# A change to a kernel

A Trainium2 kernel in raw Bass. Each change is traced through the code before it is run; then its result is given, and at the end why.

## The inputs

From the reference program:

~~~python
D_MODEL = 2048
BATCH = 1
SEQ = 256
DEPTH = 2
EPS = 1e-6
N_EVEN = (DEPTH + 1) // 2
N_ODD = DEPTH // 2
D_A = D_MODEL // 2
POOL_WINDOWS = (2, 4, 8, 16)
N_POOL_GROUPS = len(POOL_WINDOWS)
G_A = D_A // N_POOL_GROUPS
D_B = D_MODEL // 2
H_B = 4
DH_B = D_B // H_B
CHUNK = 128
D_IN_AB = D_A + 2 * D_B
D_MIX_AB = D_A + D_B
D_C = D_MODEL
CONV_K = 31
D_FF = ((8 * D_MODEL // 3 + 255) // 256) * 256
kernel_name = "hybrid_pool_sgu_conformer_block"
_drawn_inputs = setup_inputs
def setup_inputs(seed: int = 0) -> dict:
    key = jax.random.key(seed)
    ks = jax.random.split(key, 32)
    f32 = jnp.float32
    nrm = lambda k, shape, scale: (jax.random.normal(k, shape, f32) * scale).astype(f32)
    gain = lambda k, shape: 1.0 + 0.05 * jax.random.normal(k, shape, f32)
    bias = lambda k, shape: 0.02 * jax.random.normal(k, shape, f32)
    NE, NO, L = N_EVEN, N_ODD, DEPTH
    return {
        "x": jax.random.normal(ks[0], (BATCH, SEQ, D_MODEL), f32),
        "ab_norm_pre": gain(ks[1], (NE, D_MODEL)),
        "ab_w_in": nrm(ks[2], (NE, D_MODEL, D_IN_AB), D_MODEL ** -0.5),
        "a_w_group": nrm(ks[3], (NE, N_POOL_GROUPS, G_A, G_A), G_A ** -0.5),
        "a_scale": 0.5 + 0.1 * jax.random.normal(ks[4], (NE, D_A), f32),
        "b_ln_g": gain(ks[5], (NE, D_B)),
        "b_ln_b": bias(ks[6], (NE, D_B)),
        "b_w_s": nrm(ks[7], (NE, H_B, CHUNK, CHUNK), CHUNK ** -0.5),
        "b_b_s": gain(ks[8], (NE, H_B, CHUNK)),
        "ab_w_out": nrm(ks[9], (NE, D_MIX_AB, D_MODEL), D_MIX_AB ** -0.5),
        "ab_norm_post": gain(ks[10], (NE, D_MODEL)),
        "c_norm_pre": gain(ks[11], (NO, D_MODEL)),
        "c_w_pw1": nrm(ks[12], (NO, D_MODEL, 2 * D_C), D_MODEL ** -0.5),
        "c_b_pw1": bias(ks[13], (NO, 2 * D_C)),
        "c_w_dw": nrm(ks[14], (NO, CONV_K, D_C), CONV_K ** -0.5),
        "c_b_dw": bias(ks[15], (NO, D_C)),
        "c_ln_g": gain(ks[16], (NO, D_C)),
        "c_ln_b": bias(ks[17], (NO, D_C)),
        "c_w_pw2": nrm(ks[18], (NO, D_C, D_MODEL), D_C ** -0.5),
        "c_b_pw2": bias(ks[19], (NO, D_MODEL)),
        "c_norm_post": gain(ks[20], (NO, D_MODEL)),
        "f_norm_pre": gain(ks[21], (L, D_MODEL)),
        "f_w_gate": nrm(ks[22], (L, D_MODEL, D_FF), D_MODEL ** -0.5),
        "f_w_up": nrm(ks[23], (L, D_MODEL, D_FF), D_MODEL ** -0.5),
        "f_w_down": nrm(ks[24], (L, D_FF, D_MODEL), D_FF ** -0.5),
        "f_norm_post": gain(ks[25], (L, D_MODEL)),
    }
def setup_inputs(seed=0):
    import zlib
    import numpy as np
    out = dict(_drawn_inputs(seed))
    spreads = {}
    factors = {'b_ln_b': 5.994, 'c_b_pw1': 4.765, 'c_ln_b': 5.033, 'c_b_pw2': 3.196}
    for name, (base, spread) in spreads.items():
        noise = np.random.default_rng([zlib.crc32(name.encode()), seed]).standard_normal(out[name].shape)
        drawn = base * np.exp(spread * noise) if base else spread * noise
        out[name] = __import__('jax').numpy.asarray(drawn.astype(out[name].dtype))
    for name, factor in factors.items():
        out[name] = (out[name] * factor).astype(out[name].dtype)
    return out
~~~

## The kernel

This version passes the check below. Parts that the changes do not touch are left out, as marked.

~~~python
from contextlib import ExitStack
import concourse.bass as bass
import numpy as np
from concourse import mybir
F32 = mybir.dt.float32
F32R = mybir.dt.float32r
ALU = mybir.AluOpType
ACT = mybir.ActivationFunctionType
AX = mybir.AxisListType
P = 128
D = 2048
SEQ = 256
T = SEQ // P
KT = D // P
DA = D // 2
DFF = 5632
FT = DFF // P
WINDOWS = (2, 4, 8, 16)
HEADS = 4
TAPS = 31
PAD = TAPS - 1
EPS = 1e-6
UNIT = 1024
BANK = 512
FFC = DFF // BANK
CC = 256
CCH = D // CC
Q_V = 0
Q_CONST = 4
Q_A = 5
Q_U = 9
Q_OUT = 13
Q_F0 = Q_OUT + 8
Q_FF = FFC * KT // 4
Q_DOWN = 2 * FT // 4
Q_PW1 = Q_F0 + Q_FF + Q_DOWN
Q_PW2 = Q_PW1 + CCH * KT // 2 // 4
Q_F1 = Q_PW2 + 8
Q_END = Q_F1 + Q_FF + Q_DOWN
Y_LAST = [(Q_OUT + 3, Q_OUT + 7), (Q_F0 + Q_FF + FFC - 1, Q_PW1 - 1), (Q_PW2 + 3, Q_F1 - 1), (Q_F1 + Q_FF + FFC - 1, Q_END - 1)]
SQ_ORDER = [0, 1, 2, 3, 4, 5, CCH - 1, CCH - 2]
SQ_POOL = CCH - 2
Q_POOL0, Q_POOL1 = Q_PW1, Q_PW2 + 1
V_PRE = {"ab": 0, "f0": 16, "c": 32, "f1": 48}
V_ASCALE = 64
V_BA, V_BG, V_BDW, V_LNG, V_LNB = 72, 88, 104, 120, 136
V_ALL = 152
def hi_count(q, s):
    return q * 4 + (s + 1)
def used_count(q, s):
    before_consts = isinstance(q, int) and q < Q_CONST
    return (q if before_consts else q - 1) * 4 + (s + 1)
def lo_count(q, s, after_pool=False):
    return (q - (Q_POOL1 - Q_POOL0 if after_pool else 0)) * 4 + (s + 1)
def y_square(e, t, c):
    at = 2 * t + c if c < 2 else 2 + c + t * (6 if e == 1 else 2)
    return 8 + 16 * e + at
def x_square(b, t, c):
    if b == 0:
        return 4 * t + c
    return 8 + 16 * (b - 1) + (6 * (t + 1) + c if b == 2 else 8 + 4 * t + c)
def by_tile_halves(t, c):
    return 4 * (c // 2) + 2 * t + c % 2
def added(b, t, c):
    return 8 * (b - 1) + (4 * t + c if b % 2 == 0 else by_tile_halves(t, c)) + 1
def turned(b, t, c):
    return 8 * b + (2 * c + t if b == 0 else 4 * t + c if b == 2 else by_tile_halves(t, c)) + 1
def parted(b, t, c):
    return 8 * b + (2 * c + t if b == 0 else by_tile_halves(t, c)) + 1
def lo_pool_count(q, s):
    return (q - Q_POOL0) * 4 + (s + 1)
def trunk(nc, d_x, d_units, d_vecs, d_taps, d_ident, d_bs, d_lng, d_lnb, d_bpw2, d_post, d_out):
    with ExitStack() as ctx:
        sb = lambda name, shape, dt=F32: ctx.enter_context(nc.sbuf_tensor(name, shape, dt))
        sem = lambda name: ctx.enter_context(nc.semaphore(name))
        x = sb("x", [P, T, D])
        xT_hi = sb("xT_hi", [P, KT, SEQ], F32R)
        xT_lo = sb("xT_lo", [P, KT, SEQ], F32R)
        raw = sb("raw", [P, 4, UNIT])
        w_hi = sb("w_hi", [P, 4, UNIT], F32R)
        w_lo = sb("w_lo", [P, 4, UNIT], F32R)
        gpost = sb("gpost", [P, D])
        tok = sb("tok", [P, D])
        junk = sb("junk", [P, 2, BANK], mybir.dt.bfloat16)
        vecs = sb("vecs", [P, V_ALL])
        ident = sb("ident", [P, P])
        warm = sb("warm", [P, 1])
        ones = sb("ones", [P, P])
        rs_row = sb("rs_row", [P, 1, SEQ])
        pow_exp = sb("pow_exp", [P, 1])
# ... lines 91 to 95 left out
        x_rs = sb("x_rs", [P, T])
        rs_diag = tok[:, 0:T * P].rearrange("p (t n) -> p t n", n=P)
        acc = ctx.enter_context(nc.psum_tensor("acc", [P, 8, BANK], F32))
        with ExitStack() as m:
            mb = lambda name, shape, dt=F32: m.enter_context(nc.sbuf_tensor(name, shape, dt))
            mix_hi = mb("mix_hi", [P, KT, SEQ], F32R)
            mix_lo = mb("mix_lo", [P, KT, SEQ], F32R)
            vm = mb("vm", [P, D])
            vd_hi = mb("vd_hi", [P, D], F32R)
            vd_lo = mb("vd_lo", [P, D], F32R)
            c_hi = mb("c_hi", [P, 4, UNIT], F32R)
            c_lo = mb("c_lo", [P, 4, UNIT], F32R)
            bs = mb("bs", [P, HEADS, P])
            bn = mb("bn", [P, T, 12])
            mv = mb("mv", [P, T, 2])
            ln_var = mb("ln_var", [P, T])
            ln_rs = mb("ln_rs", [P, T])
        with ExitStack() as m:
            mb = lambda name, shape, dt=F32: m.enter_context(nc.sbuf_tensor(name, shape, dt))
            cT_hi = mb("cT_hi", [P, KT, SEQ], F32R)
            cT_lo = mb("cT_lo", [P, KT, SEQ], F32R)
            conv = mb("conv", [P, KT, SEQ])
            taps = mb("taps", [P, KT, TAPS])
            taps_now = mb("taps_now", [P, 2, TAPS])
            g_now = mb("g_now", [P, 2, PAD + SEQ])
            g_last = mb("g_last", [P, 2, PAD + SEQ])
            sig = mb("sig", [P, 2, 2, SEQ])
            lin = mb("lin", [P, 2, 2, SEQ])
            sq = mb("sq", [P, 2, 2, SEQ])
            prod = mb("prod", [P, 4, SEQ])
            conv_sum = mb("conv_sum", [P, 2, SEQ])
            sq_sum = mb("sq_sum", [P, 2, SEQ])
            one_mean = mb("one_mean", [P, 1])
            cst = mb("cst", [P, T, 2])
            cvar = mb("cvar", [P, T, 2])
            crs = mb("crs", [P, T])
            diag = mb("diag", [P, 2, SEQ])
        with ExitStack() as m:
            mb = lambda name, shape, dt=F32: m.enter_context(nc.sbuf_tensor(name, shape, dt))
            hT_hi = mb("hT_hi", [P, FT, SEQ], F32R)
            hT_lo = mb("hT_lo", [P, FT, SEQ], F32R)
        raw_landed = [sem(f"raw_landed{s}") for s in range(4)]
        x_landed = [[sem(f"x_landed{t}{h}") for h in range(2)] for t in range(T)]
        vecs_landed = sem("vecs_landed")
        ident_landed = sem("ident_landed")
        post_landed = sem("post_landed")
        bs_landed = sem("bs_landed")
        lngb_landed = sem("lngb_landed")
        taps_landed = sem("taps_landed")
        bpw2_landed = sem("bpw2_landed")
        out_stored = sem("out_stored")
        hi_ready = sem("hi_ready")
        lo_ready = sem("lo_ready")
        lo_ready_pool = sem("lo_ready_pool")
        units_used = sem("units_used")
        consts_set = sem("consts_set")
        w_s_masked = sem("w_s_masked")
        y0_ready = sem("y0_ready")
        squared = sem("squared")
        y_gained = sem("y_gained")
        y_var_ready = sem("y_var_ready")
        y_rs_ready = sem("y_rs_ready")
        x_ready = sem("x_ready")
        x_var_ready = sem("x_var_ready")
        x_rs_ready = sem("x_rs_ready")
        rs_diag_ready = sem("rs_diag_ready")
        rs_spread = sem("rs_spread")
        rs_row_ready = sem("rs_row_ready")
        x_turned = sem("x_turned")
        xT_hi_ready = sem("xT_hi_ready")
        xT_lo_ready = sem("xT_lo_ready")
        dve_step = sem("dve_step")
        in0_ready = sem("in0_ready")
        v_gelu = sem("v_gelu")
        v_var_ready = sem("v_var_ready")
        v_rs_ready = sem("v_rs_ready")
        v_normed = sem("v_normed")
        v_hi_ready = sem("v_hi_ready")
        v_lo_ready = sem("v_lo_ready")
        mixed_ready = sem("mixed_ready")
        mixed_kept = sem("mixed_kept")
# ... lines 177 to 198 left out
        conv_ready = sem("conv_ready")
        gate_ready = sem("gate_ready")
        conv_last_ready = sem("conv_last_ready")
        prod_ready = sem("prod_ready")
# ... lines 203 to 216 left out
        def y_bank(par, t, c):
            return 4 * (par if c >= 2 else 1 - par) + 2 * t + c % 2
        def turn_bank(b, par, t, c):
            return y_bank(par, t, c) if b else 4 + 2 * t + c % 2
        def wait_sum(eng, t, ready0, count0, q):
            if t == 0:
                eng.wait_ge(ready0, count0)
            else:
                eng.wait_ge(units_used, used_count(q, 3))
        def wait_y(eng, e, j, t):
            wait_sum(eng, t, y0_ready, 2 * e + j + 1, Y_LAST[e][j])
        def pairs(bank):
            return acc[:, bank, :].rearrange("p (k n) -> p k n", n=P)
        block = ctx.enter_context(nc.Block())
        @block.sync
        def _(sp):
            def load(q, s):
                sp.dma_start(raw[:, s, :], d_units[q * 4 + s]).then_inc(raw_landed[s], 16)
            def load_x(t, h):
                hs = slice(h * UNIT, (h + 1) * UNIT)
                sp.dma_start(x[:, t, hs], d_x[t * P:(t + 1) * P, hs]).then_inc(x_landed[t][h], 16)
# ... lines 238 to 250 left out
            with sp.Fori(Q_POOL0 + 1, Q_POOL1 + 1) as q:
                for s in range(4):
                    sp.wait_ge(lo_ready_pool, lo_pool_count(q - 1, s))
                    load(q, s)
            with sp.Fori(Q_POOL1 + 1, Q_END) as q:
# ... lines 256 to 258 left out
            for t in range(T):
                for c in range(4):
                    cs = slice(c * BANK, (c + 1) * BANK)
                    sp.wait_ge(x_ready, added(4, t, c))
                    sp.dma_start(d_out[t * P:(t + 1) * P, cs], x[:, t, cs]).then_inc(out_stored, 16)
            sp.wait_ge(out_stored, 16 * 4 * T)
        @block.gpsimd
        def _(pool):
            def inv_root(ready, count, out, var, done):
                pool.wait_ge(ready, count)
                nc.gpsimd.tensor_tensor(out, var, pow_exp[:].to_broadcast([P, out.shape[-1]]), ALU.pow).then_inc(done, 1)
            def load_post(e):
                if e:
                    pool.wait_ge(y_gained, 8 * e)
                pool.dma_start(gpost[:], d_post[e:e + 1, :].to_broadcast([P, D])).then_inc(post_landed, 16)
            def norm_in(b):
                for t in range(T):
                    inv_root(x_var_ready, 2 * b + t + 1, x_rs[:, t:t + 1], x_var[:, t, 1:2], x_rs_ready)
            def split(q, s):
                pool.wait_ge(hi_ready, hi_count(q, s))
                nc.gpsimd.tensor_tensor(w_lo[:, s, :], raw[:, s, :], w_hi[:, s, :],
                                        ALU.subtract).then_inc(lo_ready_pool, 1)
            def norm_out(e):
                y = [(y_var_ready, 2 * e + t + 1, y_rs[:, t:t + 1], y_var[:, t, 1:2], y_rs_ready) for t in range(T)]
                x_ = [(x_var_ready, 2 * e + t + 3, x_rs[:, t:t + 1], x_var[:, t, 1:2], x_rs_ready) for t in range(T)]
                if e == 1:
                    inv_root(*y[0])
                    split(Q_PW1, 0)
                    inv_root(*x_[0])
                    inv_root(*y[1])
                    split(Q_PW1, 1)
                    inv_root(*x_[1])
                    split(Q_PW1, 2)
                    split(Q_PW1, 3)
                else:
                    for root in y if e == 3 else y + x_:
                        inv_root(*root)
            nc.gpsimd.memset(pow_exp[:], -0.5).then_inc(consts_set, 1)
            nc.gpsimd.memset(ones[:], 1.0).then_inc(consts_set, 1)
            pool.wait_ge(consts_set, 1)
            norm_in(0)
            load_post(0)
            pool.dma_start(bs[:], d_bs[0:1].to_broadcast([P, HEADS, P])).then_inc(bs_landed, 16)
            pool.wait_ge(raw_landed[3], 16 * (Q_CONST + 1))
            w_s = raw[:, 3, BANK:].rearrange("p (h n) -> p h n", h=HEADS)
            nc.gpsimd.affine_select(out=w_s, in_=w_s, compare_op=ALU.is_ge, fill=0.0, base=0,
                                    pattern=[[0, HEADS], [1, P]], channel_multiplier=-1).then_inc(w_s_masked, 1)
            pool.wait_ge(rs_spread, 1)
            pool.dma_start(tok[:, 0:DA], d_lng[0:1, :].to_broadcast([P, DA])).then_inc(lngb_landed, 16)
            pool.dma_start(tok[:, DA:D], d_lnb[0:1, :].to_broadcast([P, DA])).then_inc(lngb_landed, 16)
            for t in range(T):
                inv_root(v_var_ready, t + 1, ln_rs[:, t:t + 1], ln_var[:, t:t + 1], v_rs_ready)
            norm_out(0)
            load_post(1)
            norm_out(1)
            load_post(2)
            wait_y(pool, 1, 1, 1)
            nc.gpsimd.memset(g_now[:, :, 0:PAD], 0.0).then_inc(consts_set, 1)
            nc.gpsimd.memset(g_last[:, :, 0:PAD], 0.0).then_inc(consts_set, 1)
            nc.gpsimd.memset(one_mean[:], 1.0 / D).then_inc(consts_set, 1)
            pool.dma_start(taps[:], d_taps).then_inc(taps_landed, 16)
            pool.wait_ge(x_turned, 24)
            pool.dma_start(tok[0:1, :], d_bpw2[0:1, :]).then_inc(bpw2_landed, 16)
            with pool.Fori(Q_PW1 + 1, Q_PW2) as q:
                for s in range(4):
                    split(q, s)
            pool.wait_ge(gate_ready, CCH)
            for n in range(2):
                nc.gpsimd.tensor_tensor(g_last[:, n, PAD:], lin[:, 1, n, :], sig[:, 1, n, :],
                                        ALU.mult).then_inc(glu_last_ready, 1)
            for c in range(1, SQ_POOL):
                pool.wait_ge(conv_ready, 2 * (c + 1))
                pool.wait_ge(sq_ready, c + 1)
                if c > 1:
                    pool.wait_ge(sq_added, 2 * (c - 1))
                first = (conv[:, 0:2, :], sq[:, 0]) if c == 1 else (conv_sum[:], sq_sum[:])
                nc.gpsimd.tensor_tensor(conv_sum[:], first[0], conv[:, 2 * c:2 * c + 2, :], ALU.add).then_inc(sq_added, 1)
                nc.gpsimd.tensor_tensor(sq_sum[:], first[1], sq[:, c % 2], ALU.add).then_inc(sq_added, 1)
                if c == 3:
                    for s in range(4):
                        split(Q_PW2, s)
            inv_root(cvar_ready, 1, crs[:], cvar[:, :, 1], crs_ready)
            norm_out(2)
            load_post(3)
            norm_out(3)
        @block.scalar
        def _(act):
            def split(q, s, gain=None, dst=None):
                act.wait_ge(raw_landed[s], (q + 1) * 16)
                if dst is None and not (isinstance(q, int) and q == 0):
                    act.wait_ge(units_used, used_count(q - (2 if isinstance(q, int) and q == Q_A else 1), s))
                out = w_hi[:, s, :] if dst is None else dst[:, s, :]
                scale = 1.0 if gain is None else vecs[:, gain:gain + 1]
                nc.scalar.activation(out, raw[:, s, :], ACT.Copy, scale=scale).then_inc(hi_ready, 1)
            def split_quad(q, gain=None, k0=0):
                for s in range(4):
                    split(q, s, None if gain is None else gain + k0 + s)
            def square(n, src, total):
                if n >= 2:
                    act.wait_ge(squared, n - 1)
                nc.scalar.activation(junk[:, n % 2, :], src, ACT.Square, accum_out=total).then_inc(squared, 1)
            def square_y(e, par, t, cs):
                for c in cs:
                    j = c // 2
                    wait_y(act, e, j, t)
                    square(y_square(e, t, c), acc[:, y_bank(par, t, c), :], y_sums[:, t, c:c + 1])
            def square_x(b, t, cs):
                for c in cs:
                    if b:
                        act.wait_ge(x_ready, added(b, t, c))
                    else:
                        act.wait_ge(x_landed[t][c // 2], 16)
                    square(x_square(b, t, c), x[:, t, c * BANK:(c + 1) * BANK], x_sums[:, t, c:c + 1])
            def hi_xT(b, par, t, cs, gain=None):
                for c in cs:
                    act.wait_ge(x_turned, turned(b, t, c))
                    src = pairs(turn_bank(b, par, t, c))
                    dst = xT_hi[:, 4 * c:4 * c + 4, t * P:(t + 1) * P]
                    if gain is None:
                        nc.scalar.activation(dst, src, ACT.Copy).then_inc(xT_hi_ready, 1)
                    else:
                        for n in range(4):
                            g = gain + 4 * c + n
                            last = nc.scalar.activation(dst[:, n, :], src[:, n, :], ACT.Copy, scale=vecs[:, g:g + 1])
                        last.then_inc(xT_hi_ready, 1)
            def open_ffn(e, par, q, gain):
# ... lines 385 to 403 left out
            ab = V_PRE["ab"]
            act.wait_ge(consts_set, 1)
            nc.scalar.activation(warm[:], pow_exp[:], ACT.Square)
            hi_xT(0, 1, 0, (0,))
# ... lines 408 to 433 left out
            for t in range(T):
                split(Q_A + 2, 2 * t, ab + 8 + 2 * t)
                act.wait_ge(v_normed, t + 1)
                nc.scalar.activation(vd_hi[:, t * DA:(t + 1) * DA], vm[:, t * DA:(t + 1) * DA],
                                     ACT.Copy).then_inc(v_hi_ready, 1)
                split(Q_A + 2, 2 * t + 1, ab + 9 + 2 * t)
            split_quad(Q_A + 3, ab, 12)
            split_quad(Q_U, ab, 0)
            for t in range(T):
                wait_sum(act, t, in0_ready, 2, Q_A + 3)
                for h in range(2):
                    n = t * 4 + h * 2
                    nc.scalar.activation(mix_hi[:, 8 + n:10 + n, :], acc[:, 4 + 2 * t + h, :].rearrange(
                        "p (k n) -> p k n", n=SEQ), ACT.Copy, scale=x_rs[:, t:t + 1]).then_inc(a_hi_ready, 1)
            split_quad(Q_U + 1, ab, 4)
            for g in range(4):
                act.wait_ge(pooled_ready, g + 1)
                nc.scalar.activation(vd_hi[:, g * BANK:(g + 1) * BANK], acc[:, 4 + g, :], ACT.Copy).then_inc(pd_hi_ready, 1)
            split_quad(Q_U + 2, ab, 8)
            for g in range(4):
# ... lines 454 to 464 left out
            for g in range(4):
                act.wait_ge(gated_ready, g + 1)
                nc.scalar.activation(mix_hi[:, 8 + 2 * g:10 + 2 * g, :], vm[:, g * BANK:(g + 1) * BANK].rearrange(
                    "p (k n) -> p k n", n=SEQ), ACT.Copy).then_inc(gb_hi_ready, 1)
                split(Q_OUT + 1, g)
            split_quad(Q_OUT + 2)
# ... lines 471 to 477 left out
            def ffn(layer, q0, gain, par, e):
                act.wait_ge(x_rs_ready, 2 * (e - 1) + 4)
                def silu(i, bank_par, t):
                    wait_sum(act, t, gu0_ready, i + (11 * layer + 1), i * 4 + (q0 + 3))
                    nc.scalar.activation(tok[:, t * DA + BANK:(t + 1) * DA], acc[:, 4 * bank_par + 2 * t, :],
                                         ACT.Silu, scale=x_rs[:, t:t + 1]).then_inc(silu_ready, 1)
                def hi_hid(i, bank_par, t):
                    act.wait_ge(hid_turned, i * 2 + (22 * layer + t + 1))
                    nc.scalar.activation(hT_hi[:, bass.ts(i, 4), t * P:(t + 1) * P], pairs(4 * bank_par + 2 * t),
                                         ACT.Copy).then_inc(hT_hi_ready, 1)
                def chunk(i, bank_par):
                    split_quad(i * 4 + q0, gain, 0)
                    silu(i - 1, bank_par, 0)
                    silu(i - 1, bank_par, 1)
                    split_quad(i * 4 + (q0 + 1), gain, 4)
                    hi_hid(i - 1, bank_par, 0)
                    hi_hid(i - 1, bank_par, 1)
                    split_quad(i * 4 + (q0 + 2), gain, 8)
                    split_quad(i * 4 + (q0 + 3), gain, 12)
# ... lines 497 to 511 left out
                    split_quad(q)
            ffn(0, Q_F0, V_PRE["f0"], 1, 1)
            c_gain = V_PRE["c"]
            square_y(1, 1, 0, (2, 3))
            split(Q_PW1, 0)
            square_x(2, 0, range(4))
            square_y(1, 1, 1, (2, 3))
            split(Q_PW1, 1)
            square_x(2, 1, range(4))
            hi_xT(2, 1, 0, (0, 1), c_gain)
            hi_xT(2, 1, 1, (0, 1), c_gain)
            split(Q_PW1, 2)
            split(Q_PW1, 3)
            hi_xT(2, 1, 0, (2, 3), c_gain)
            hi_xT(2, 1, 1, (2, 3), c_gain)
            def gate(c, par):
                split_quad(c * 2 + (Q_PW1 + 1))
                split_quad(c * 2 + (Q_PW1 + 2))
                act.wait_ge(units_used, used_count(c * 2 + (Q_PW1 + 1), 3))
                if not isinstance(c, int) or c >= 2:
                    act.wait_ge(glu_ready, c * 2 - 2)
                for n in range(2):
                    k = c * 2 + n
                    nc.scalar.activation(sig[:, par, n, :], acc[:, 4 * par + n, SEQ:2 * SEQ], ACT.Sigmoid,
                                         bias=vecs[:, bass.ds(V_BG + k, 1)])
                    last = nc.scalar.activation(lin[:, par, n, :], acc[:, 4 * par + n, 0:SEQ], ACT.Identity,
                                                bias=vecs[:, bass.ds(V_BA + k, 1)])
                last.then_inc(gate_ready, 1)
            gate(0, 0)
            gate(1, 1)
            with act.Fori(1, CCH // 2) as n:
                gate(n * 2, 0)
                gate(n * 2 + 1, 1)
            def square_conv(place, c):
                if c == CCH - 1:
                    act.wait_ge(conv_last_ready, 2)
                else:
                    act.wait_ge(conv_ready, 2 * (c + 1))
                if 2 <= place < SQ_POOL + 2:
                    act.wait_ge(sq_added, 2 * max(place - 2, 1))
                nc.scalar.activation(sq[:, place % 2], conv[:, 2 * c:2 * c + 2, :], ACT.Square).then_inc(sq_ready, 1)
            def hi_c(k):
                act.wait_ge(c_silu, k + 1)
                nc.scalar.activation(cT_hi[:, k, :], conv[:, k, :], ACT.Copy).then_inc(cT_hi_ready, 1)
            square_conv(0, 0)
            square_conv(1, 1)
            act.wait_ge(taps_landed, 16)
            act.wait_ge(glu_last_ready, 2)
            for j in range(TAPS):
                for n in range(2):
                    i = 2 * j + n
                    if i >= 4:
                        act.wait_ge(prod_used, i - 3)
                    k = 2 * (CCH - 1) + n
                    nc.scalar.activation(prod[:, i % 4, :], g_last[:, n, j:j + SEQ], ACT.Copy,
                                         scale=taps[:, k, j:j + 1]).then_inc(prod_ready, 1)
                if j % 6 == 5 and 2 + j // 6 < SQ_POOL:
                    square_conv(2 + j // 6, 2 + j // 6)
            act.wait_ge(prod_used, 2 * TAPS)
            for n in range(2):
                k = 2 * (CCH - 1) + n
                nc.scalar.activation(conv[:, k, :], acc[:, 4, n * SEQ:(n + 1) * SEQ], ACT.Identity,
                                     bias=vecs[:, V_BDW + k:V_BDW + k + 1]).then_inc(conv_last_ready, 1)
            square_conv(6, SQ_ORDER[6])
            square_conv(7, SQ_ORDER[7])
            for k in range(KT):
# ... lines 578 to 582 left out
                if k >= KT // 2 and k % 2:
                    split(Q_PW2 + 1, k // 2 - KT // 4)
            hi_c(KT - 1)
            for k in range(2, 5):
                split_quad(Q_PW2 + k)
            square_y(2, 1, 0, (0, 1))
            square_y(2, 1, 1, (0, 1))
            for k in range(5, 8):
                split_quad(Q_PW2 + k)
            open_ffn(2, 1, Q_F1, V_PRE["f1"])
            ffn(1, Q_F1, V_PRE["f1"], 0, 3)
# ... lines 594 to 596 left out
        def _(dve):
            steps = [0]
            def after(ins):
                steps[0] += 1
                ins.then_inc(dve_step, 1)
                dve.wait_ge(dve_step, steps[0])
            def split(q, s, gain=None, dst=None):
                dve.wait_ge(hi_ready, hi_count(q, s))
                out, hi = (w_lo, w_hi) if dst is None else dst
                if gain is None:
                    ins = nc.vector.tensor_tensor(out[:, s, :], raw[:, s, :], hi[:, s, :], ALU.subtract)
                else:
                    ins = nc.vector.scalar_tensor_tensor(out[:, s, :], raw[:, s, :], vecs[:, gain:gain + 1], hi[:, s, :],
                                                         ALU.mult, ALU.subtract)
                ins.then_inc(lo_ready, 1)
            def split_quad(q, gain=None, k0=0):
                for s in range(4):
                    split(q, s, None if gain is None else gain + k0 + s)
            def gain_y(e, par, t, cs):
                dve.wait_ge(post_landed, 16 * (e + 1))
                for c in cs:
                    dve.wait_ge(squared, y_square(e, t, c) + 1)
                    b = y_bank(par, t, c)
                    nc.vector.tensor_tensor(acc[:, b, :], acc[:, b, :], gpost[:, c * BANK:(c + 1) * BANK],
                                            ALU.mult).then_inc(y_gained, 1)
            def mean_square(sums, var, t, count, ready):
                dve.wait_ge(squared, count)
                after(nc.vector.reduce_sum(var[:, t, 0:1], sums[:, t, :], axis=AX.X))
                nc.vector.tensor_scalar(var[:, t, 1:2], var[:, t, 0:1], 1.0 / D, EPS, ALU.mult, ALU.add).then_inc(ready, 1)
            def spread_rs(b, t):
                dve.wait_ge(x_rs_ready, 2 * b + t + 1)
                nc.vector.tensor_scalar(rs_diag[:, t, :], ident[:], x_rs[:, t:t + 1], None, ALU.mult).then_inc(rs_diag_ready, 1)
            def add_y(e, par, t, cs):
                for c in cs:
                    dve.wait_ge(y_rs_ready, 2 * e + t + 1)
                    dve.wait_ge(y_gained, 8 * e + (2 * t + c if c < 2 else 2 + 2 * t + c) + 1)
                    xs = x[:, t, c * BANK:(c + 1) * BANK]
                    nc.vector.scalar_tensor_tensor(xs, acc[:, y_bank(par, t, c), :], y_rs[:, t:t + 1], xs,
                                                   ALU.mult, ALU.add).then_inc(x_ready, 1)
            def lo_xT(b, par, t, cs, gain=None):
                for c in cs:
# ... lines 638 to 641 left out
                    if gain is None:
                        nc.vector.tensor_tensor(dst, src, hi, ALU.subtract).then_inc(xT_lo_ready, 1)
                    else:
                        for n in range(4):
# ... lines 646 to 710 left out
            for t in range(T):
# ... lines 712 to 719 left out
                after(nc.vector.tensor_tensor(vt, vt, tok[:, 0:DA], ALU.mult))
                nc.vector.tensor_tensor(vt, vt, tok[:, DA:D], ALU.add).then_inc(v_normed, 1)
                if t == 0:
                    split(Q_A + 1, 3, ab + 7)
            split(Q_A + 2, 1, ab + 9)
            for t in range(T):
                dve.wait_ge(v_hi_ready, t + 1)
                dve.wait_ge(v_normed, t + 1)
                nc.vector.tensor_tensor(vd_lo[:, t * DA:(t + 1) * DA], vm[:, t * DA:(t + 1) * DA],
                                        vd_hi[:, t * DA:(t + 1) * DA], ALU.subtract).then_inc(v_lo_ready, 1)
                split(Q_A + 2, 2 + t, ab + 10 + t)
            dve.wait_ge(bs_landed, 16)
# ... lines 732 to 738 left out
            for t in range(T):
                for h in range(2):
                    n = t * 4 + h * 2
                    dve.wait_ge(a_hi_ready, 2 * t + h + 1)
                    nc.vector.scalar_tensor_tensor(mix_lo[:, 8 + n:10 + n, :], acc[:, 4 + 2 * t + h, :].rearrange(
                        "p (k n) -> p k n", n=SEQ), x_rs[:, t:t + 1], mix_hi[:, 8 + n:10 + n, :],
                        ALU.mult, ALU.subtract).then_inc(a_lo_ready, 1)
            split_quad(Q_U + 1, ab, 4)
            for g in range(4):
                dve.wait_ge(pd_hi_ready, g + 1)
                nc.vector.tensor_tensor(vd_lo[:, g * BANK:(g + 1) * BANK], acc[:, 4 + g, :],
                                        vd_hi[:, g * BANK:(g + 1) * BANK], ALU.subtract).then_inc(pd_lo_ready, 1)
            split_quad(Q_U + 2, ab, 8)
            for g in range(4):
# ... lines 753 to 771 left out
            for g in range(4):
                dve.wait_ge(gb_hi_ready, g + 1)
                nc.vector.tensor_tensor(mix_lo[:, 8 + 2 * g:10 + 2 * g, :], vm[:, g * BANK:(g + 1) * BANK].rearrange(
                    "p (k n) -> p k n", n=SEQ), mix_hi[:, 8 + 2 * g:10 + 2 * g, :], ALU.subtract).then_inc(gb_lo_ready, 1)
                split(Q_OUT + 1, g)
            for k in range(2, 5):
# ... lines 778 to 783 left out
            def ffn(layer, q0, gain, par, e):
                dve.wait_ge(x_rs_ready, 2 * (e - 1) + 4)
                def hidden(i, bank_par, t):
                    dve.wait_ge(silu_ready, i * 2 + (22 * layer + t + 1))
                    nc.vector.scalar_tensor_tensor(tok[:, t * DA:t * DA + BANK], acc[:, 4 * bank_par + 2 * t + 1, :],
                                                   x_rs[:, t:t + 1], tok[:, t * DA + BANK:(t + 1) * DA],
                                                   ALU.mult, ALU.mult).then_inc(hid_ready, 1)
                def lo_hid(i, bank_par, t):
                    dve.wait_ge(hT_hi_ready, i * 2 + (22 * layer + t + 1))
                    nc.vector.tensor_tensor(hT_lo[:, bass.ts(i, 4), t * P:(t + 1) * P], pairs(4 * bank_par + 2 * t),
                                            hT_hi[:, bass.ts(i, 4), t * P:(t + 1) * P], ALU.subtract).then_inc(hT_lo_ready, 1)
                def chunk(i, bank_par):
                    split_quad(i * 4 + q0, gain, 0)
                    hidden(i - 1, bank_par, 0)
                    hidden(i - 1, bank_par, 1)
                    split_quad(i * 4 + (q0 + 1), gain, 4)
                    lo_hid(i - 1, bank_par, 0)
                    lo_hid(i - 1, bank_par, 1)
                    split_quad(i * 4 + (q0 + 2), gain, 8)
                    split_quad(i * 4 + (q0 + 3), gain, 12)
# ... lines 804 to 832 left out
            for cs in ((0, 1), (2, 3)):
                for t in range(T):
                    lo_xT(2, 1, t, cs, c_gain)
            dve.wait_ge(consts_set, 5)
            dve.wait_ge(taps_landed, 16)
            def glu(c, par, g):
                dve.wait_ge(gate_ready, c + 1)
                for n in range(2):
                    nc.vector.tensor_tensor(g[:, n, PAD:], lin[:, par, n, :], sig[:, par, n, :], ALU.mult).then_inc(glu_ready, 1)
# ... lines 842 to 862 left out
            def chunk(c, par):
                if not isinstance(c, int) or c:
                    dve.wait_ge(conv_ready, c * 2)
                glu(c, par, g_now)
                convolve(c)
            def lo_c(k):
                dve.wait_ge(cT_hi_ready, k + 1)
                nc.vector.tensor_tensor(cT_lo[:, k, :], conv[:, k, :], cT_hi[:, k, :], ALU.subtract).then_inc(cT_lo_ready, 1)
            chunk(0, 0)
            chunk(1, 1)
            with dve.Fori(1, CCH // 2 - 1) as i:
                chunk(i * 2, 0)
                chunk(i * 2 + 1, 1)
            dve.wait_ge(conv_ready, 2 * (CCH - 2))
            glu(CCH - 2, 0, g_now)
            convolve(CCH - 2)
            dve.wait_ge(sq_summed, CCH - SQ_POOL + 1)
            after(nc.vector.tensor_copy(cst[:].rearrange("p t n -> p (t n)"), acc[:, 6, 0:2 * T]))
            after(nc.vector.tensor_tensor(cvar[:, :, 0], cst[:, :, 0], cst[:, :, 0], ALU.mult))
# ... lines 882 to 890 left out
            def centre(k):
                nc.vector.tensor_tensor(conv[:, k, :], conv[:, k, :], acc[:, 7, 0:SEQ], ALU.subtract).then_inc(c_centred, 1)
            dve.wait_ge(cst_spread, 1)
            centre(0)
# ... lines 895 to 922 left out
        def _(pe):
            mm = nc.tensor.matmul
            def wait_split(q, s):
                if isinstance(q, int) and q >= Q_POOL1:
                    pe.wait_ge(lo_ready, lo_count(q, s, True))
                elif isinstance(q, int) and q >= Q_POOL0:
                    pe.wait_ge(lo_ready_pool, lo_pool_count(q, s))
                else:
                    pe.wait_ge(lo_ready, lo_count(q, s))
            def unit_by_token(s, lhs_hi, lhs_lo, k, par, t, start, stop):
                xh, xl = lhs_hi[:, k, t * P:(t + 1) * P], lhs_lo[:, k, t * P:(t + 1) * P]
                for xs, ws in ((xh, w_hi), (xh, w_lo), (xl, w_hi)):
                    for h in range(2):
                        last = mm(acc[:, 4 * par + 2 * t + h, :], xs, ws[:, s, h * BANK:(h + 1) * BANK],
                                  start=start and ws is w_hi and xs is xh, stop=stop and xs is xl)
                return last
            def block_by_channel(s, col, k, bank, half, start, stop):
                out = acc[:, bank, half * SEQ:(half + 1) * SEQ]
                wh, wl = w_hi[:, s, col:col + P], w_lo[:, s, col:col + P]
                mm(out, wh, xT_hi[:, k, :], start=start and half == 0, stop=False, skip_group_check=True)
                mm(out, wh, xT_lo[:, k, :], start=False, stop=False, skip_group_check=True)
                return mm(out, wl, xT_hi[:, k, :], start=False, stop=stop, skip_group_check=True)
# ... lines 945 to 977 left out
            def turn_first(b, y_par):
                def before(t, s):
                    if t == 1 and s == 3:
                        turn_x(b, y_par, 0, (0, 1))
                return before
# ... lines 983 to 997 left out
            def x_quads(q, b, y_par, par, stop, after_pool=False):
                for c in range(1, 4):
                    pe.wait_ge(xT_lo_ready, parted(b, 1, c))
                    def turn_rest(t, s):
                        if t == 0 and s >= 2:
                            turn_x(b, y_par, s - 2, (2, 3))
                    quad(q + c, xT_hi, xT_lo, 4 * c, par, stop=stop if c == 3 else None, after_pool=after_pool,
                         before=turn_rest if c == 1 and b % 2 else None)
            pe.wait_ge(ident_landed, 16)
            def turn_next(q):
                def before(t, s):
                    c = {(0, 3): 1, (1, 0): 2, (1, 2): 3}.get((q, s))
                    if t == 0 and c is not None:
                        for tile in range(T):
                            turn_x(0, 1, tile, (c,))
                    if q == 0 and s == 0:
                        pe.wait_ge(xT_lo_ready, parted(0, t, 0))
                    if q == 3 and s == 0 and t == 0:
                        pe.wait_ge(consts_set, 2)
                        pe.wait_ge(rs_diag_ready, T)
                        mm(acc[:, 4, 0:SEQ], ones[:], tok[:, 0:SEQ], start=True, stop=True).then_inc(rs_spread, 1)
                return before
            turn_x(0, 1, 0, (0,))
# ... lines 1021 to 1027 left out
            for c in range(4):
                quad(Q_A + c, xT_hi, xT_lo, 4 * c, 1, start=c == 0, stop=in0_ready if c == 3 else None)
                if c == 2:
                    for k in range(8):
                        h = k // 2
                        for t in range(T):
# ... lines 1034 to 1037 left out
                            mm(out, vd_hi[:, vs], c_hi[:, 3, ws], start=True, stop=False)
                            mm(out, vd_hi[:, vs], c_lo[:, 3, ws], start=False, stop=False)
                            last = mm(out, vd_lo[:, vs], c_hi[:, 3, ws], start=False, stop=True)
                        if k % 2:
                            last.then_inc(mixed_ready, 1)
            pe.wait_ge(mixed_kept, HEADS)
            for c in range(4):
# ... lines 1045 to 1049 left out
                if c == 0:
                    pe.wait_ge(a_lo_ready, 4)
                    for k in range(8):
                        g = k // 2
                        out = acc[:, 4 + g, (k % 2) * SEQ:(k % 2 + 1) * SEQ]
                        for t in range(T):
# ... lines 1056 to 1058 left out
                            o = out if t == 0 else out[:, P:SEQ]
                            mm(o, mix_hi[:, a, ac], c_hi[:, band[0], band[1]], start=t == 0, stop=False, skip_group_check=True)
                            mm(o, mix_hi[:, a, ac], c_lo[:, band[0], band[1]], start=False, stop=False, skip_group_check=True)
                            last = mm(o, mix_lo[:, a, ac], c_hi[:, band[0], band[1]], start=False, stop=t == 1,
                                      skip_group_check=True)
                        if k % 2:
                            last.then_inc(pooled_ready, 1)
                if c == 1:
                    for g in range(4):
                        pe.wait_ge(pd_lo_ready, g + 1)
                        for n in range(2):
                            out = acc[:, 4 + g, n * SEQ:(n + 1) * SEQ]
                            for cb in range(2):
                                w0 = (g % 2) * 2 * SEQ + cb * SEQ + n * P
                                ws = slice(w0, w0 + P)
                                ds = slice((2 * g + cb) * SEQ, (2 * g + cb + 1) * SEQ)
                                mm(out, c_hi[:, g // 2, ws], vd_hi[:, ds], start=cb == 0, stop=False)
                                mm(out, c_hi[:, g // 2, ws], vd_lo[:, ds], start=False, stop=False)
                                last = mm(out, c_lo[:, g // 2, ws], vd_hi[:, ds], start=False, stop=cb == 1)
                        last.then_inc(group_ready, 1)
            pe.wait_ge(ga_lo_ready, 4)
# ... lines 1080 to 1086 left out
            def ffn(layer, q0, b, y_par, par):
                pool = layer == 1
                open_ffn(q0, b, y_par, par, pool)
                x_quads(q0, b, y_par, par, gu0_ready, pool)
                def turn_hidden(i, bank_par):
                    for t in range(T):
                        pe.wait_ge(hid_ready, i * 2 + (22 * layer + t + 1))
                        for n in range(4):
                            last = nc.tensor.transpose(pairs(4 * bank_par + 2 * t)[:, n, :],
                                                       tok[:, t * DA + n * P:t * DA + (n + 1) * P], ident[:])
                        last.then_inc(hid_turned, 1)
                def chunk(i, bank_par):
                    for c in range(4):
                        quad(i * 4 + (q0 + c), xT_hi, xT_lo, 4 * c, bank_par, start=c == 0,
                             stop=gu0_ready if c == 3 else None, after_pool=pool)
                        if c == 0:
                            turn_hidden(i - 1, 1 - bank_par)
                with pe.Fori(0, (FFC - 1) // 2) as n:
                    chunk(n * 2 + 1, 1 - par)
                    chunk(n * 2 + 2, par)
                qd = q0 + Q_FF
                pe.wait_ge(hT_lo_ready, 22 * layer + 20)
                for j in range(2):
                    for c in range(FFC):
                        if j == 0:
                            pe.wait_ge(hT_lo_ready, 22 * layer + 2 * (c + 1))
                        quad(qd + j * FFC + c, hT_hi, hT_lo, 4 * c, par if j else 1 - par, start=c == 0,
                             stop=y0_ready if c == FFC - 1 else None, after_pool=pool, by_tile=j == 1 and c == FFC - 1)
                        if j == 0 and c == 0:
                            turn_hidden(FFC - 1, par)
            ffn(0, Q_F0, 1, 0, 1)
            for t in range(T):
                turn_x(2, 1, t, range(4))
            def add_bias(j):
                for t in range(T):
                    for h in range(2):
                        mm(acc[:, 4 * j + 2 * t + h, :], ones[0:1, :], tok[0:1, j * UNIT + h * BANK:j * UNIT + (h + 1) * BANK],
                           start=True, stop=False)
            def conv_in(c, par, dynamic=True):
                for u in range(8):
                    s = u % 4
                    q = c * 2 + (Q_PW1 + u // 4)
                    pe.wait_ge(lo_ready_pool, lo_pool_count(q, s))
                    if not dynamic and c == 0 and u % 2 == 0:
                        pe.wait_ge(xT_lo_ready, parted(2, 1, u // 2))
                    for kk in range(2):
                        k = 2 * u + kk
                        for n in range(4):
                            last = block_by_channel(s, kk * 2 * CC + n * P, k, 4 * par + n % 2, n // 2, k == 0, k == KT - 1)
                    last.then_inc(units_used, 1)
            conv_in(0, 0, False)
            conv_in(1, 1, False)
            with pe.Fori(1, CCH // 2) as i:
                pe.wait_ge(gate_ready, i * 2 - 1)
                conv_in(i * 2, 0)
                pe.wait_ge(gate_ready, i * 2)
                conv_in(i * 2 + 1, 1)
            pe.wait_ge(bpw2_landed, 16)
            pe.wait_ge(gate_ready, CCH - 1)
            add_bias(0)
            pe.wait_ge(gate_ready, CCH)
            for i in range(2 * TAPS):
                pe.wait_ge(prod_ready, i + 1)
                mm(acc[:, 4, (i % 2) * SEQ:(i % 2 + 1) * SEQ], ident[:], prod[:, i % 4, :], start=i == 0,
                   stop=i >= 2 * TAPS - 2, skip_group_check=True).then_inc(prod_used, 1)
            def sum_channels(n, values, squares, ready, squares_ready):
                for square in range(2):
                    pe.wait_ge(*(squares_ready if square else ready))
                    for b in range(2):
                        src = squares[:, b, :] if square else values[:, b, :]
                        for t in range(T):
                            last = mm(acc[:, 6, 2 * t + square:2 * t + square + 1], src[:, t * P:(t + 1) * P], one_mean[:],
                                      start=n + square + b + t == 0, stop=n == 2 and b == 1, skip_group_check=True)
                last.then_inc(sq_summed, 1)
            pe.wait_ge(consts_set, 5)
            by_pool = (sq_added, 2 * (SQ_POOL - 1))
            sum_channels(0, conv_sum, sq_sum, by_pool, by_pool)
            for n in (1, 2):
                place = SQ_POOL - 1 + n
                c = SQ_ORDER[place]
                sum_channels(n, conv[:, 2 * c:2 * c + 2, :], sq[:, place % 2],
                             (conv_last_ready, 2) if c == CCH - 1 else (conv_ready, 2 * (c + 1)), (sq_ready, place + 1))
            for i in range(2):
                pe.wait_ge(cst_diag_ready, i + 1)
                mm(acc[:, 7 - i, 0:SEQ], ones[:], diag[:, i, :], start=True, stop=True).then_inc(cst_spread, 1)
            for j in range(2):
                if j:
                    add_bias(1)
                for c in range(4):
                    end = j == 1 and c == 3
                    ready = (lambda t, s: pe.wait_ge(cT_lo_ready, 4 * c + s + 1)) if j == 0 else None
                    quad(Q_PW2 + 4 * j + c, cT_hi, cT_lo, 4 * c, j, stop=y0_ready if c == 3 else None,
                         before=turn_first(3, 1) if end else ready, by_tile=end)
            ffn(1, Q_F1, 3, 1, 0)
def bands():
    out = np.zeros((P, 4 * SEQ + 4 * P), np.float32)
    s, t = np.arange(SEQ)[:, None], np.arange(SEQ)[None, :]
    for g, w in enumerate(WINDOWS):
        m = np.where((t >= s) & (t - s < w), np.float32(1) / np.minimum(t + 1, w).astype(np.float32), np.float32(0))
        m = m.astype(np.float32) - (s == t).astype(np.float32)
        out[:, g * SEQ:(g + 1) * SEQ] = m[:P]
        out[:, 4 * SEQ + g * P:4 * SEQ + (g + 1) * P] = m[P:, P:]
    return out
def by_k(w, cols):
    k, n = w.shape
    return w.reshape(k // P, P, n // cols, cols).transpose(2, 0, 1, 3)
def weight_units(ab_w_in, a_w_group, b_w_s, ab_w_out, c_w_pw1, c_w_pw2, f_w_gate, f_w_up, f_w_down):
    band = bands()
    groups = a_w_group[0].reshape(4, 2, P, 2 * P).transpose(2, 0, 1, 3).reshape(P, 2, UNIT).transpose(1, 0, 2)
    spatial = b_w_s[0].transpose(2, 0, 1).reshape(P, HEADS * P)
    w_in = by_k(ab_w_in[0], UNIT)
    out = [w_in[2], groups, band[None, :, :UNIT], np.concatenate([band[:, UNIT:], spatial], axis=1)[None],
           w_in[0], w_in[1]]
    def ffn(i):
        gate_up = np.concatenate([by_k(f_w_gate[i], BANK), by_k(f_w_up[i], BANK)], axis=3)
        return [gate_up.reshape(-1, P, UNIT), by_k(f_w_down[i], UNIT).reshape(-1, P, UNIT)]
    out += [by_k(ab_w_out[0], UNIT).reshape(-1, P, UNIT)] + ffn(0)
    pw1 = c_w_pw1[0].reshape(KT // 2, 2, P, 2, CCH, CC).transpose(4, 0, 2, 1, 3, 5)
    out += [pw1.reshape(-1, P, UNIT), by_k(c_w_pw2[0], UNIT).reshape(-1, P, UNIT)] + ffn(1)
    return np.concatenate([np.asarray(a, np.float32).reshape(-1, P, UNIT) for a in out])
def columns(v):
    return v.reshape(-1, P).T
def kernel(x, ab_norm_pre, ab_w_in, a_w_group, a_scale, b_ln_g, b_ln_b, b_w_s, b_b_s, ab_w_out, ab_norm_post,
# ... lines 1210 to 1230 left out
    args = [nc.dram_tensor("in_" + n, v.shape, mybir.dt.from_np(v.dtype), kind="ExternalInput").ap() for n, v in arrays.items()]
    out = nc.dram_tensor("out", (SEQ, D), F32, kind="ExternalOutput").ap()
# ... lines 1233 to 1236 left out
~~~

## The check

Each version is built for the chip and then run in the instruction-level simulator with its race detector on. The run must end, and the outputs must be finite and agree with the reference within bounds. A version can fail by a data race, a semaphore race, a deadlock, NaN or inf, wrong values, a read of memory that it has not written, or a refusal by the build. The simulator fills memory that was never written with NaN and refuses most reads of bytes that still belong to an earlier tile.

## Change 1, to the kernel above

~~~diff
--- before.py
+++ after.py
@@ -130,6 +130,8 @@
             cvar = mb("cvar", [P, T, 2])
             crs = mb("crs", [P, T])
             diag = mb("diag", [P, 2, SEQ])
+            bias_rows = mb("bias_rows", [2 * 32, D], F32R)
+            ones_r = mb("ones_r", [2 * 32, P], F32R)
         with ExitStack() as m:
             mb = lambda name, shape, dt=F32: m.enter_context(nc.sbuf_tensor(name, shape, dt))
             hT_hi = mb("hT_hi", [P, FT, SEQ], F32R)
@@ -143,6 +145,8 @@
         lngb_landed = sem("lngb_landed")
         taps_landed = sem("taps_landed")
         bpw2_landed = sem("bpw2_landed")
+        bias_hi_ready = sem("bias_hi_ready")
+        bias_lo_ready = sem("bias_lo_ready")
         out_stored = sem("out_stored")
         hi_ready = sem("hi_ready")
         lo_ready = sem("lo_ready")
@@ -318,7 +322,9 @@
             nc.gpsimd.memset(one_mean[:], 1.0 / D).then_inc(consts_set, 1)
             pool.dma_start(taps[:], d_taps).then_inc(taps_landed, 16)
             pool.wait_ge(x_turned, 24)
-            pool.dma_start(tok[0:1, :], d_bpw2[0:1, :]).then_inc(bpw2_landed, 16)
+            for row in (0, 32):
+                pool.dma_start(tok[row:row + 1, :], d_bpw2[0:1, :]).then_inc(bpw2_landed, 16)
+            nc.gpsimd.memset(bias_rows[:], 0.0).then_inc(consts_set, 1)
             with pool.Fori(Q_PW1 + 1, Q_PW2) as q:
                 for s in range(4):
                     split(q, s)
@@ -337,6 +343,9 @@
                 if c == 3:
                     for s in range(4):
                         split(Q_PW2, s)
+                    pool.wait_ge(bias_hi_ready, 3)
+                    nc.gpsimd.tensor_tensor(bias_rows[32:33, :], tok[32:33, :], bias_rows[32:33, :],
+                                            ALU.subtract).then_inc(bias_lo_ready, 1)
             inv_root(cvar_ready, 1, crs[:], cvar[:, :, 1], crs_ready)
             norm_out(2)
             load_post(3)
@@ -539,6 +548,11 @@
                 last.then_inc(gate_ready, 1)
             gate(0, 0)
             gate(1, 1)
+            act.wait_ge(bpw2_landed, 32)
+            act.wait_ge(consts_set, 6)
+            for row in (0, 32):
+                nc.scalar.activation(bias_rows[row:row + 1, :], tok[row:row + 1, :], ACT.Copy).then_inc(bias_hi_ready, 1)
+            nc.scalar.activation(ones_r[:], ones[0:64, :], ACT.Copy).then_inc(bias_hi_ready, 1)
             with act.Fori(1, CCH // 2) as n:
                 gate(n * 2, 0)
                 gate(n * 2 + 1, 1)
@@ -1120,7 +1134,7 @@
             def add_bias(j):
                 for t in range(T):
                     for h in range(2):
-                        mm(acc[:, 4 * j + 2 * t + h, :], ones[0:1, :], tok[0:1, j * UNIT + h * BANK:j * UNIT + (h + 1) * BANK],
+                        mm(acc[:, 4 * j + 2 * t + h, :], ones_r[:], bias_rows[:, j * UNIT + h * BANK:j * UNIT + (h + 1) * BANK],
                            start=True, stop=False)
             def conv_in(c, par, dynamic=True):
                 for u in range(8):
@@ -1141,9 +1155,6 @@
                 conv_in(i * 2, 0)
                 pe.wait_ge(gate_ready, i * 2)
                 conv_in(i * 2 + 1, 1)
-            pe.wait_ge(bpw2_landed, 16)
-            pe.wait_ge(gate_ready, CCH - 1)
-            add_bias(0)
             pe.wait_ge(gate_ready, CCH)
             for i in range(2 * TAPS):
                 pe.wait_ge(prod_ready, i + 1)
@@ -1166,6 +1177,8 @@
                 c = SQ_ORDER[place]
                 sum_channels(n, conv[:, 2 * c:2 * c + 2, :], sq[:, place % 2],
                              (conv_last_ready, 2) if c == CCH - 1 else (conv_ready, 2 * (c + 1)), (sq_ready, place + 1))
+            pe.wait_ge(bias_lo_ready, 1)
+            add_bias(0)
             for i in range(2):
                 pe.wait_ge(cst_diag_ready, i + 1)
                 mm(acc[:, 7 - i, 0:SEQ], ones[:], diag[:, i, :], start=True, stop=True).then_inc(cst_spread, 1)
~~~

### Trace

1. The diff, hunk by hunk.
 - `bias_rows` [64, 2048] F32R and `ones_r` [64, 128] F32R join the convolution scope.
 - New semaphores: `bias_hi_ready`, `bias_lo_ready`.
 - Pool: `d_bpw2` goes to `tok` rows 0 and 32, two increments of 16 on `bpw2_landed`. A memset of `bias_rows` is a sixth `consts_set` increment.
 - Pool, at `c == 3`: wait for `bias_hi_ready` 3, then `bias_rows[32]` = `tok[32] - bias_rows[32]`.
 - Act, after `gate(1, 1)`: two waits, two row copies, one copy of `ones`.
 - PE: `add_bias` reads the new tiles with K = 64. `add_bias(0)` moves from before the tap matmuls to after `sum_channels`, and the waits `bpw2_landed` 16 and `gate_ready` CCH-1 go.

2. Space. In bytes per partition, the convolution scope holds `cT_hi`, `cT_lo`, `conv` 49152; `taps`, `taps_now` 2232; `g_now`, `g_last` 4576; `sig`, `lin`, `sq` 12288; `prod` 4096; the sums 4096; the small tiles 44; `diag` 2048. That is 78532. The new tiles add 8192 + 512, giving 87236. The first scope holds at least 90112 + 2048 (`bs`), so the peak does not move.

3. The scopes reuse addresses: `hT_hi` ends at 45056 and `hT_lo` at 90112. Near 78532 to 87236 the new tiles lie on `hT_lo`. Can the memset land while PE still reads `hT_lo` of layer 0? Pool first passes `wait_y(pool, 1, 1, 1)`, which is `units_used` at `used_count(Q_PW1 - 1, 3)`, the last unit of that down projection, and then `x_turned` 24. The TensorE page of the Trainium skill says matmuls complete in program order, so every `hT_lo` read is over. Act writes `ones_r` only after `consts_set` 6, which follows the same wait.

4. The other end: layer 1 writes `hT_lo` over these tiles. DVE does so after `hT_hi_ready`, act's copy waits for `hid_turned`, and PE issues those transposes after `add_bias(1)`, whose matmuls complete earlier. Ordered.

5. The `consts_set` count. Before: `pow_exp` 1, `ones` 2, then `g_now` 3, `g_last` 4, `one_mean` 5. The new memset makes 6. Could a wait for 5 be met by the sixth in place of an earlier one? All six are pool instructions on one FIFO queue, and the sixth follows `one_mean` there; value 5 therefore means the first five. Act's wait for 6 means all, `ones` included, so reading `ones[0:64, :]` is covered.

6. `tok` rows. Earlier users of `tok` (the two `lngb_landed` loads and the layer norm of `v` that reads them, `silu`, `hidden`, `turn_hidden`, `rs_diag`) take all partitions, so row 32 has the same predecessors as row 0. `x_turned` 24 equals `turned(2, 1, 3)` = 16 + 7 + 1. The bodies of `turn_x` and `open_ffn` are left out, so what they read from `tok` is not judged. Both DMAs raise `bpw2_landed`; act waits for 32, the full total, so partial increments of the two cannot satisfy it early.

7. Who writes `bias_rows` before PE reads it? The memset zeroes all 64 rows. Act, after `consts_set` 6, writes rows 0 and 32 with the rounded bias, then `ones_r`; `bias_hi_ready` reaches 3. Pool waits for 3 and rewrites row 32 with the remainder. PE waits for `bias_lo_ready` 1, which follows all of these. The in-place subtraction reads each element before replacing it, and the row lies on a single Q7 core.

8. Values. With K = 64 and ones everywhere, the product is row 0 + row 32 + 62 zero rows, that is hi + lo = bias, in every output row. The column slices are unchanged. The remainder in row 32 keeps the precision the rounding loses.

9. Legality. Start partitions are 0 and 32; the matmul operands are both F32R, start at partition 0, and the output is 512 fp32, one bank. The subtraction has the dtypes of pool's existing `split`: F32 minus F32R into F32R. The memset into an F32R tile has no printed twin; the Trainium skill does not say whether that dtype is refused. Zero is exact in any rounding.

10. Banks of the moved `add_bias(0)`: 0 to 3. `conv_in` with par 0 uses banks 0 and 1, last read by `gate(6, 0)`, which is `gate_ready` 7; PE has kept `pe.wait_ge(gate_ready, CCH)`, 8, before the taps. That covers the dropped wait. Banks 2 and 3 held turned `x`; `conv_in(0)` waited up to `parted(2, 1, 3)` = 24, so their readers are done. The tap sum is in bank 4, channel sums in 6, the spreads in 7 and 6: `start=True` on 0 to 3 clears none of their bits. The quads of `Q_PW2` come later on PE and add on top, as `quad` is called without `start` (its body is left out).

11. `add_bias(1)` writes banks 4 to 7 at its old place, with its operands already covered by the wait in step 7. Only operand dtype and K differ there.

12. Does a cycle form? Act at `bpw2_landed` 32 and `consts_set` 6 needs pool past `x_turned` 24; PE's turns for block 2 precede `conv_in`, and act's `hi_xT` calls are behind it. Pool issues the DMAs and memset before its `Fori`, so it needs no later act work. Pool's wait for 3 comes long after `gate_ready` 8, which act reaches only past those copies. PE's wait for `bias_lo_ready` follows `by_pool`, `sq_added` 10, while pool sets the bias at `c == 3`, before its trips 4 and 5. No cycle.

13. Later writes to `tok`: layer 1's `silu` and `hidden` depend on sums that PE makes after `bias_lo_ready`. Pool's read of row 32 and act's reads are thereby finished.

14. Weighing. No printed line leaves a fault. The riskiest new access is PE's read of `bias_rows`, written by four instructions on two engines; `pe.wait_ge(bias_lo_ready, 1)` closes it through `pool.wait_ge(bias_hi_ready, 3)`. The remaining doubt is a builder refusal of the F32R memset. The forecast is that the version passes.

Verdict before the run: it passes the check (chance of passing: 80 in 100).

### Result

The version was refused by the build.

~~~text
AssertionError: memset: ap has dtype dt.float32r, which MEMSET cannot write (the compiler back end fails NEFF generation with NCC_IXCG864, an ISA check); memset a float32 bitcast of the access pattern instead, ap.bitcast(dt.float32), which fills it with the constant's float32 bits (a float32r matmul truncates the low 12 mantissa bits of whatever the tile holds)
  line 1246, in kernel: trunk(nc, *args, out)
  line 269, in trunk: @block.gpsimd
  line 327, in _: nc.gpsimd.memset(bias_rows[:], 0.0).then_inc(consts_set, 1)
~~~

## Trying a fix

The message says that MEMSET cannot write an access pattern of dtype float32r, and it names `nc.gpsimd.memset(bias_rows[:], 0.0)`. Change 1 declares `bias_rows` as F32R and adds that memset, so the refusal comes at build time, before any ordering matters. Step 9 left this dtype open without deciding it. The other printed memsets write `pow_exp`, `ones`, `g_now`, `g_last` and `one_mean`, all F32 by the default of `sb` or `mb`; `ones_r` is filled by an act copy. A repair has to give the memset a float32 view of the same bytes. Zero has the same bits in both dtypes, and the tile must stay F32R for the matmul operands, so the view belongs on the memset alone, not on the declaration.

~~~diff
--- before.py
+++ after.py
@@ -325,5 +325,5 @@
             for row in (0, 32):
                 pool.dma_start(tok[row:row + 1, :], d_bpw2[0:1, :]).then_inc(bpw2_landed, 16)
-            nc.gpsimd.memset(bias_rows[:], 0.0).then_inc(consts_set, 1)
+            nc.gpsimd.memset(bias_rows[:].bitcast(F32), 0.0).then_inc(consts_set, 1)
             with pool.Fori(Q_PW1 + 1, Q_PW2) as q:
                 for s in range(4):
~~~

The float32 view is the form the message itself names, and it zeroes the same 64 rows. The instruction keeps its place and its increment, so `consts_set` still reaches 6 and no space is added. The remaining risk is a fault that the refusal hid: a check on the F32R matmul whose zero rows were written as float32, or a race on `tok` or on the reused `hT_lo` bytes. The printed waits order those accesses, so a pass is likely. Chance of passing: 85 in 100.

The patched version failed with a data race.

~~~text
RaceCondition: Serialization hazard (Pool instruction with Q7 core 2 reading SBUF partitions 32-47 then Pool instruction with Q7 core 0 reading SBUF partitions 32-47): the earlier instruction is Pool instruction #109 and engine Pool is only synchronized with Pool instructions through #103 when the current instruction issues; two Q7 cores both reading, or both writing, the same 16 SBUF partitions at the same time can corrupt data and hang the Pool engine (seen on trn2 hardware). Make the Pool engine wait for the earlier instruction's completion before it issues the current one.
Earlier instruction:
I-338 :  PL TensorTensor wait:S[hi_ready]>=416 out=[dt.float32r@w_lo_set+3072:[[4096, 128], [1, 1024]]] in=[dt.float32@raw_set+3072:[[4096, 128], [1, 1024]], dt.float32r@w_hi_set+3072:[[4096, 128], [1, 1024]]] op=AluOpType.subtract  update:S[lo_ready_pool]++1
Current instruction:
[cut]
~~~

### A second try, on top of the first

The dtype refusal is gone; a data race that it hid now shows. Pool counts its Q7 cores from an operand's start partition. `split(Q_PW2, 3)`, instruction #109, starts at partition 0, so core 2 reads partitions 32-47; the subtraction on `tok[32:33, :]` starts at 32, so core 0 reads there. The last pool completion known is #103, from `sq_added` 4 at `c == 3`, and `bias_hi_ready` is raised by act alone. A repair needs a wait for #109: `lo_ready_pool` at `lo_pool_count(Q_PW2, 3)`, 68. The same slip follows: the `conv_sum` addition of `c == 4` starts at 0 and waits only for `sq_added` 6, so a wait for `bias_lo_ready` 1 comes after the subtraction. Row 32 stays, since engine operands start there legally.

~~~diff
--- before.py
+++ after.py
@@ -345,6 +345,8 @@
                         split(Q_PW2, s)
                     pool.wait_ge(bias_hi_ready, 3)
+                    pool.wait_ge(lo_ready_pool, lo_pool_count(Q_PW2, 3))
                     nc.gpsimd.tensor_tensor(bias_rows[32:33, :], tok[32:33, :], bias_rows[32:33, :],
                                             ALU.subtract).then_inc(bias_lo_ready, 1)
+                    pool.wait_ge(bias_lo_ready, 1)
             inv_root(cvar_ready, 1, crs[:], cvar[:, :, 1], crs_ready)
             norm_out(2)
~~~

Both waits are for pool's own earlier completions, so neither can form a cycle. `lo_ready_pool` ends at 17 quads of 4, which is 68, so the first wait counts every increment there is; the second counts the only one. Core 0 is thus alone on partitions 32-47 during the subtraction, and the later additions start after it. What remains is a hidden fault in later stages, such as the moved `add_bias(0)` or left-out readers of `tok`. Chance of passing: 86 in 100.

The patched version passed the check.

The pass confirms the float32 view and the two pool waits together; no run took the first wait without the second, so that the second is needed follows from the rule and not from a run, and the patched version was not run on a chip. The first try's "The printed waits order those accesses" was false: no printed wait kept the subtraction's read of `tok[32:33, :]` after the end of the `split` before it. The patch cures the fault and keeps the whole change. It gives up the overlap of the subtraction with the pool work on either side. "waits only for `sq_added` 6" is false: that addition also waits for `conv_ready` 10 and `sq_ready` 5, which count no pool work.

## Why change 1 failed

The first rule, that MEMSET does not write a float32r access pattern, comes from the build's message. The kernel before the change kept to it: its printed memsets fill F32 tiles. A float32 view is enough here, because the bits of 0.0 are all zero; the 62 unused rows add nothing to the product.

The second rule shows once the build accepts the memset. The GPSIMD page of the Trainium skill says that consecutive Pool instructions are no barrier between Q7 cores. The cores of a Pool compute instruction are counted from the start partition of its operands, so two neighbours that start at different partitions can put two cores, both reading or both writing, on the same 16 partitions, a hazard that is real on trn2. Before the change the printed pool compute instructions started at partition 0, so a given core kept the same partitions. The one-row subtraction broke that on both sides: against the split before it and the addition after it.

On a chip. The build refuses this version, so no program exists and nothing reaches a chip.

The trace in hindsight. Step 9 left the deciding point open. It reached the right line, "The memset into an F32R tile has no printed twin", and then closed on "Zero is exact in any rounding", which answers a question of values and not one of operand legality. Step 14 kept the refusal only as "the remaining doubt" and forecast a pass.

The printed code held the warning: every other printed write to an F32R tile is an `activation`, a `tensor_tensor` or a `scalar_tensor_tensor`. The subtraction that step 9 matched with `split` is evidence for the dtypes of `tensor_tensor` alone; it starts at another partition.

Step 7 missed the second fault. "The row lies on a single Q7 core" holds inside the subtraction, but not from one instruction to the next. `consts_set` 6 and `bias_hi_ready` 3 order the memset before it; the trace never checked the cores of the neighbouring `split`, which the first try's run then reported, nor those of the addition that follows. So step 14's "No printed line leaves a fault" was false twice over. The patched version adds a wait on each side of the subtraction.

To carry over. When a change adds a memset on a float32r tile, check the output dtype against what MEMSET can write, separately from whether the constant is exact. Other instruction kinds writing float32r do not show that a memset may. When two Pool compute instructions start at different partitions and can so put two cores, both reading or both writing, on the same 16 partitions, check that the later one issues only after the earlier one's completion is known, whichever of the two is the new one.
